# A change to a kernel

A Trainium2 kernel in raw Bass. Each change is traced through the code before it is run; then its result is given, and at the end why.

## The inputs

From the reference program:

~~~python
D_MODEL = 1024
BATCH = 1
SEQ = 1024
DEPTH = 1
CHUNK = 64
QBLOCK = 128
MIX_WIDTH = D_MODEL
DIFF_HEADS = 4
DIFF_DH = 64
DIFF_VD = 2 * DIFF_DH
FOX_HEADS = 8
FOX_DH = 64
ROPE_THETA = 500000.0
ROPE_DIM = DIFF_DH // 4
D_FF = ((8 * D_MODEL // 3 + 255) // 256) * 256
EPS = 1e-5
NEG = -1e30
DIFF_QK_W = DIFF_HEADS * 2 * DIFF_DH
DIFF_V_W = DIFF_HEADS * DIFF_VD
FOX_W = FOX_HEADS * FOX_DH
PROJ_W = 2 * DIFF_QK_W + DIFF_V_W + 3 * FOX_W + FOX_HEADS
SPLITS = (DIFF_QK_W,
          2 * DIFF_QK_W,
          2 * DIFF_QK_W + DIFF_V_W,
          2 * DIFF_QK_W + DIFF_V_W + FOX_W,
          2 * DIFF_QK_W + DIFF_V_W + 2 * FOX_W,
          2 * DIFF_QK_W + DIFF_V_W + 3 * FOX_W)
MIX_WIDTH_2 = D_MODEL
CONV_A_WIDTH = D_MODEL // 4
CONV_A_K = 3
CONV_B_WIDTH = D_MODEL // 4
CONV_B_K = 31
SB_HEAD_DIM = 64
SB_HEADS = (MIX_WIDTH_2 - CONV_A_WIDTH - CONV_B_WIDTH) // SB_HEAD_DIM
SB_WIDTH = SB_HEADS * SB_HEAD_DIM
SB_BLOCK = 128
D_FF_2 = 4 * D_MODEL
def setup_inputs(seed=0):
    out = dict(first_inputs(seed))
    for name, value in second_inputs(seed + 1).items():
        if name != "x":
            out[name + "_2"] = value
    return out
def setup_inputs(seed=0):
    import zlib
    import numpy as np
    out = dict(_drawn_inputs(seed))
    spreads = {}
    factors = {'lam_q2': 2.773,
     'subln_g': 3.939,
     'norm2_g': 3.525,
     'g_attn_2': 3.025,
     'b_conv_b_2': 22.937,
     'ln_b_g_2': 64.0,
     'ln_b_b_2': 64.0,
     'g_ffn_2': 11.287,
     'g_final_2': 8.032}
    for name, (base, spread) in spreads.items():
        noise = np.random.default_rng([zlib.crc32(name.encode()), seed]).standard_normal(out[name].shape)
        drawn = base * np.exp(spread * noise) if base else spread * noise
        out[name] = __import__('jax').numpy.asarray(drawn.astype(out[name].dtype))
    for name, factor in factors.items():
        out[name] = (out[name] * factor).astype(out[name].dtype)
    return out
~~~

## The kernel

This version passes the check below. Parts that the changes do not touch are left out, as marked.

~~~python
import math
import numpy as np
import concourse.bass as bass
from concourse import mybir
F = mybir.dt.float32
R = mybir.dt.float32r
BF = mybir.dt.bfloat16
ALU = mybir.AluOpType
ACT = mybir.ActivationFunctionType
AX = mybir.AxisListType.X
S = 1024
EPS1 = 1e-5
EPS2 = 1e-6
LN_EPS = 1e-5
LAM_INIT = 0.8 - 0.6 * math.exp(-0.0)
V_G1, V_G2, V_GF, V_GA, V_GFF, V_GFIN = 0, 8, 16, 24, 32, 40
V_SUB, V_BF, V_SGN = 48, 49, 50
V_CA, V_CB, V_BCB, V_LNG, V_LNB, V_LAM = 51, 57, 119, 121, 123, 125
NV = 129
C_ID, C_PERM, C_COS, C_SIN, C_SEL, C_MASK = 0, 128, 256, 1280, 2304, 3328
NC = C_MASK + 3 * 512
DIFF, FOX, STICK = 0, 1, 2
class Token:
    def __init__(self, sem, value=None):
        self.sem, self.value, self.needed = sem, value, False
class Queue:
    def __init__(self, sem):
        self.sem, self.items = sem, []
    def wait(self, *tokens):
        for t in tokens:
            if t is not None:
                t.needed = True
                self.items.append((None, t))
    def do(self, fn):
        t = Token(self.sem)
        self.items.append((fn, t))
        return t
    def after(self):
        self.wait([t for f, t in self.items if f is not None][-1])
        return self
    def matmul(self, *a, **k):
        return self.do(lambda e: e.matmul(*a, **k))
    def transpose(self, *a, **k):
        return self.do(lambda e: e.transpose(*a, **k))
    def activation(self, *a, **k):
        return self.do(lambda e: e.activation(*a, **k))
    def tensor_tensor(self, *a, **k):
        return self.do(lambda e: e.tensor_tensor(*a, **k))
    def tensor_scalar(self, *a, **k):
        return self.do(lambda e: e.tensor_scalar(*a, **k))
    def scalar_tensor_tensor(self, *a, **k):
        return self.do(lambda e: e.scalar_tensor_tensor(*a, **k))
    def tensor_tensor_scan(self, *a, **k):
        return self.do(lambda e: e.tensor_tensor_scan(*a, **k))
    def tensor_copy(self, *a, **k):
        return self.do(lambda e: e.tensor_copy(*a, **k))
    def reduce_max(self, *a, **k):
        return self.do(lambda e: e.reduce_max(*a, **k))
    def reciprocal(self, *a, **k):
        return self.do(lambda e: e.reciprocal(*a, **k))
    def memset(self, *a, **k):
        return self.do(lambda e: e.memset(*a, **k))
    def count(self):
        n = 0
        for fn, t in self.items:
            if fn is not None and t.needed and t.value is None:
                n += 1
                t.value = n
    def emit(self, eng):
        seen = {}
        for fn, t in self.items:
            if fn is None:
                key = id(t.sem)
                if seen.get(key, 0) < t.value:
                    eng.wait_ge(t.sem, t.value)
                    seen[key] = t.value
            else:
                ins = fn(eng)
                if t.needed and t.sem is self.sem:
                    ins.then_inc(t.sem, 1)
def program(nc, args, out, ctx):
    sem = lambda name: ctx.enter_context(nc.semaphore(name))
    PE, DV, AC, SP, PL = (Queue(sem(n)) for n in ("s_pe", "s_dve", "s_act", "s_sp", "s_pool"))
    base = 16512
    place = {}
    def at(name, shape, dt, offset):
        return nc.alloc_sbuf_tensor_at(name, shape, dt, offset=offset)
    def new(name, shape, dt, size):
        nonlocal base
        off = base
        n = 1
        for d in shape[1:]:
            n *= d
        assert n * (2 if dt == BF else 4) <= size
        base += (size + 31) // 32 * 32
        place[name] = off
        return at(name, shape, dt, off)
    RG = [new(f"R{i}", [128, 2, 8, S], R, 65536) for i in range(2)]
    XF = new("X", [128, 8, S], F, 32768)
    x0 = place["X"]
    Pb = at("Pb", [128, 2, 2, S], F, x0)
    PT = at("PT", [128, 2, 2, 512], R, x0 + 16384)
    TABF = at("TABF", [128, 2, S], F, x0 + 24576)
    TABR = at("TABR", [128, 2, S], R, x0 + 24576)
    raw = new("raw", [128, 3, 512], F, 6144)
    wh = new("wh", [128, 4, 512], R, 8192)
    wl = new("wl", [128, 4, 512], R, 8192)
    rstd = new("rstd", [128, S], F, 4096)
    P2 = new("P2", [128, 1032], F, 4128)
    mix = new("mix", [128, S], F, 4096)
    stage = new("stage", [128, 4, 512], F, 8192)
    ident = new("ident", [128, 128], F, 512)
    identb = new("identb", [128, 128], BF, 256)
    ones = new("ones", [128, 128], F, 512)
    perm = new("perm", [128, 128], F, 512)
    maskb = new("maskb", [128, 2, 256], BF, 1024)
    vec = new("vec", [128, NV + 3], F, (NV + 3) * 4)
    cq = new("cq", [128, 64], F, 256)
    sm = new("sm", [128, 32], F, 128)
    assert base <= 229368
    print('SPARE', 229368 - base)
    PS = ctx.enter_context(nc.psum_tensor("PS", [128, 8, 512], F))
    scr_mix = nc.dram_tensor("scr_mix", (8, 128, S), F, kind="Internal").ap()
    scr_x = nc.dram_tensor("scr_x", (8, 128, S), F, kind="Internal").ap()
    scr_ct = nc.dram_tensor("scr_ct", (128, S), F, kind="Internal").ap()
    v = lambda i: vec[:, i:i + 1]
    dma_sems = {}
    def dma(slot, dst, src, waits=(), q=None):
        q = q or SP
        if slot not in dma_sems:
            dma_sems[slot] = [sem("d_" + slot), 0, None]
        rec = dma_sems[slot]
        q.wait(*waits)
        if rec[2] is not None:
            q.wait(rec[2])
        rec[1] += 16
        t = Token(rec[0], rec[1])
        rec[2] = t
        q.do(lambda e, s=rec[0]: e.dma_start(dst, src).then_inc(s, 16))
        return t
    bank_free = [[] for _ in range(8)]
    def claim(b):
        PE.wait(*bank_free[b])
        bank_free[b] = []
    dense_banks = [0, 1, 2, 3, 4, 5, 6, 7]
    dense_at = [0]
    def next_bank():
        b = dense_banks[dense_at[0] % len(dense_banks)]
        dense_at[0] += 1
        claim(b)
        return b
    def side_bank():
        b = dense_banks[dense_at[0] % len(dense_banks)]
        claim(b)
        return b
    stage_free = [[] for _ in range(4)]
    stage_at = [0]
    def next_stage(q):
        while stage_free[stage_at[0] % 4] is None:
            stage_at[0] += 1
            assert any(x is not None for x in stage_free)
        i = stage_at[0] % 4
        stage_at[0] += 1
        q.wait(*stage_free[i])
        stage_free[i] = None
        return i, stage[:, i, :]
    t_vec = dma("vec", vec[:, 0:NV], args["vecs"])
    cst = args["cst"]
    t_id = dma("c0", ident[:, :], cst[:, C_ID:C_ID + 128])
    t_pm = dma("c1", perm[:, :], cst[:, C_PERM:C_PERM + 128])
    DV.wait(t_id)
    t_idb = DV.tensor_copy(identb[:, :], ident[:, :])
    t_ones = DV.memset(ones[:, :], 1.0)
    def load_mask(kind, waits):
        i, st = next_stage(SP)
        t = dma(f"st{i}", st, cst[:, C_MASK + 512 * kind:C_MASK + 512 * kind + 512])
        DV.wait(t, *waits)
        t = DV.tensor_copy(maskb[:, :, :].rearrange("p a b -> p (a b)"), st)
        stage_free[i] = [t]
        return t
    plan = []
# ... lines 182 to 186 left out
    def plan_tile(name, e, k0, nk):
        for k in range(k0, k0 + nk, 4):
            plan.append((name, e, k, min(4, k0 + nk - k)))
    def load_piece():
        n = n_load[0]
        if n >= len(plan) or n >= n_split[0] + 3:
            return
        n_load[0] += 1
        name, e, k, m = plan[n]
        slot = n % 3
        t = dma(f"raw{slot}", raw[:, slot, 0:m * 128].rearrange("p (k c) -> p k c", c=128),
                args[name][e, :, k:k + m, :], waits=[raw_free[slot]])
        pieces.append([t, None, None])
    lo_queue = [PL]
    def split_piece():
        n = n_split[0]
# ... lines 203 to 211 left out
        lo_queue[0].wait(th)
        tl = lo_queue[0].tensor_tensor(wl[:, h, 0:m], raw[:, slot, 0:m], wh[:, h, 0:m].bitcast(F), ALU.subtract)
        raw_free[slot] = tl
        pieces[n][1], pieces[n][2] = th, tl
        while n_load[0] < min(len(plan), n_split[0] + 3):
            load_piece()
    used = [0]
    def dense(name, e, k0, nk, src, evac, src_ready=None, s0=0):
# ... lines 220 to 223 left out
        for half in range(2):
            b = next_bank()
            cols = slice(512 * half, 512 * half + 512)
            last = None
            for k in range(nk):
                if half == 0 and k % 4 == 0:
# ... lines 230 to 238 left out
                PE.matmul(PS[:, b, :], wh[:, h, kc], sl, start=False, stop=False)
                last = PE.matmul(PS[:, b, :], wl[:, h, kc], sh, start=False, stop=(k == nk - 1))
                if half == 1 and (k % 4 == 3 or k == nk - 1):
                    hl_free[(first + k // 4) % 4] = last
                    if n_split[0] < min(len(plan), used[0] + 2 if k == nk - 1 else used[0] + 1):
                        split_piece()
                elif half == 0 and k == nk - 1 and n_split[0] < used[0] + 1:
                    split_piece()
                if k < nk - 1:
                    yield
            evac(half, b, last)
            yield
    def run(gen):
        for _ in gen:
            pass
    def rsqrt_of(acc, half, dim, eps, dst, waits, extra=None):
        cols = slice(512 * half, 512 * half + 512)
        b = side_bank()
        PE.wait(t_ones, *waits)
        tp = PE.matmul(PS[:, b, :], ones[:, :], acc[:, cols], start=True, stop=True)
        i, va = next_stage(DV)
        j, y = next_stage(AC)
        l, w = next_stage(AC)
        DV.wait(tp)
        if extra is None:
            t = DV.tensor_scalar(va, PS[:, b, :], 1.0 / dim, eps, ALU.mult, ALU.add)
# ... lines 265 to 269 left out
        AC.wait(t)
        AC.activation(y, va, ACT.Ln)
        ty = AC.after().activation(y, y, ACT.Exp, scale=-0.5)
        tw = AC.after().activation(w, y, ACT.Square)
        DV.wait(tw)
        DV.scalar_tensor_tensor(w, w, -0.5, va, ALU.mult, ALU.mult)
        t = DV.after().scalar_tensor_tensor(dst[:, cols], w, 1.5, y, ALU.add, ALU.mult)
        stage_free[i] = [t]
        stage_free[j] = [t]
        stage_free[l] = [t]
        return t
    plan_tile("w_fg", 0, 0, 8)
# ... lines 282 to 290 left out
    def ffn_plan(groups, up, down):
        t = 0
        for n in groups:
            for i in range(t, t + n):
                for w in up:
                    plan_tile(w, i, 0, 8)
            for e in range(8):
                plan_tile(down, e, t, n)
            t += n
    ffn_plan([8, 7, 7], ["w_gate", "w_up"], "w_down")
    CONV_TILES = [6, 8, 7, 9, 2, 4, 0, 3, 5, 1]
# ... lines 302 to 313 left out
    ready = [[] for _ in range(8)]
    acc = mix
    for e in range(8):
        tx = dma(f"x{e}", XF[:, e, :], args["xT"][e])
        if e == 0:
            AC.wait(tx)
# ... lines 320 to 324 left out
        AC.wait(t_vec)
        th = AC.activation(hsrc[:, 0, e, :], XF[:, e, :], ACT.Copy, scale=v(V_G1 + e))
        if e:
            PL.wait(t_sq)
            t_acc = PL.tensor_tensor(acc[:, :], acc[:, :], P2[:, 0:S], ALU.add)
        DV.wait(th)
        tl = DV.scalar_tensor_tensor(hsrc[:, 1, e, :], XF[:, e, :], v(V_G1 + e), hsrc[:, 0, e, :].bitcast(F), ALU.mult, ALU.subtract)
        ready[e] = [th, tl]
    x_dead = tl
    rstd_ready = []
    A_ = [Pb[:, i // 2, i % 2, :] for i in range(4)]
    def fg_evac(half, b, t):
        cols = slice(512 * half, 512 * half + 512)
        DV.wait(t, x_dead, *rstd_ready)
        bank_free[b] = [DV.tensor_tensor(A_[0][:, cols], PS[:, b, :], rstd[:, cols], ALU.mult)]
    gen = dense("w_fg", 0, 0, 8, hsrc, fg_evac, ready)
    for _ in range(7):
        next(gen)
    rstd_ready += [rsqrt_of(acc, h, S, EPS1, rstd, [t_acc]) for h in range(2)]
    run(gen)
    AC.wait(*bank_free[(dense_at[0] - 1) % 8])
    AC.activation(A_[1], A_[0], ACT.Abs, bias=v(V_BF))
    AC.after().activation(A_[1], A_[1], ACT.Exp, scale=-1.0)
    t = AC.after().activation(A_[1], A_[1], ACT.Ln, bias=1.0)
    DV.after().tensor_scalar(A_[2], A_[0], v(V_BF), 0.0, ALU.add, ALU.min)
    DV.wait(t)
    DV.after().tensor_tensor(A_[2], A_[2], A_[1], ALU.subtract)
    DV.memset(A_[0], 1.0)
    t_cum = DV.after().tensor_tensor_scan(A_[3], A_[0], A_[2], 0.0, ALU.mult, ALU.add)
    DV.after().tensor_scalar(A_[1], A_[3], v(V_SGN), None, ALU.mult)
    ctv = PT[:, 0, :, :].rearrange("p a b -> p (a b)")
    t = DV.after().tensor_copy(ctv, A_[1])
    t = DV.after().tensor_tensor(ctv[32:64, :], A_[1][32:64, :], ctv[32:64, :].bitcast(F), ALU.subtract)
    t_ct = dma("ct", scr_ct, ctv.bitcast(F), waits=[t])
    def cum_by_query():
        for half in range(2):
            b = side_bank()
            PE.wait(t_cum, t_id)
            for i in range(4):
                t = PE.transpose(
                    PS[:, b, 128 * i:128 * i + 128], A_[3][:, 512 * half + 128 * i:512 * half + 128 * i + 128], ident[:, :])
            DV.wait(t)
            t = DV.tensor_copy(
                cq[:, 32 * half:32 * half + 32].rearrange("p (t h) -> p t h", h=8),
                PS[:, b, :].rearrange("p (t c) -> p t c", c=128)[:, :, 0:8])
            bank_free[b] = [t]
        return t
    t_tab = dma("tab", TABF[:, :, :].rearrange("p a b -> p (a b)"), cst[:, C_COS:C_COS + 2 * S], waits=[x_dead])
    t_mask = load_mask(DIFF, [])
    lamc = sm[:, 0:1]
    DV.wait(t_vec)
    DV.tensor_tensor(sm[:, 2:4], vec[:, V_LAM:V_LAM + 2], vec[:, V_LAM + 2:V_LAM + 4], ALU.mult)
    g08 = DV.tensor_scalar(sm[:, 1:2], v(V_SUB), 1.0 - LAM_INIT, None, ALU.mult)
    b = side_bank()
    PE.wait(g08)
    t = PE.matmul(PS[:, b, 0:2], ones[:, :], sm[:, 2:4], start=True, stop=True)
    AC.wait(t)
    t = AC.activation(sm[:, 4:6], PS[:, b, 0:2], ACT.Exp)
    bank_free[b] = [t]
    DV.wait(t)
    DV.tensor_tensor(sm[:, 6:7], sm[:, 5:6], sm[:, 4:5], ALU.subtract)
    t_lam = DV.after().tensor_scalar(lamc, sm[:, 6:7], -LAM_INIT, None, ALU.add)
    class Unit:
        def __init__(self, kind, index, region, half):
            self.kind, self.index = kind, index
            r = region[:, :, :, :].rearrange("p a b s -> p (a b s)")[:, 8192 * half:8192 * half + 8192]
            part = lambda i: r[:, 2048 * i:2048 * i + 2048].rearrange("p (a s) -> p a s", a=2)
            self.QQ, self.KH, self.KL = part(0), part(1), part(2)
            self.V = r[:, 6144:8192].rearrange("p (t c) -> p t c", c=256)
            self.q, self.k, self.v = [], [], []
            self.qk_done = self.pv_done = None
    A0, B0 = slice(0, 64), slice(64, 128)
    def project(u, name, cols, src, prev, freed, src_ready=None):
        later = []
        for which in range(3):
            def split(half, i, st, td, which=which):
                cc = slice(512 * half, 512 * half + 512)
                hi, lo = (u.QQ, u.QQ) if which == 0 else (u.KH, u.KL)
                AC.wait(td, *freed)
                DV.wait(*freed)
                if prev is not None:
                    AC.wait(prev.qk_done)
                    DV.wait(prev.qk_done)
                AC.activation(hi[A0, 0, cc], st[A0, :], ACT.Copy)
                ta = AC.activation(hi[B0, 1, cc], st[B0, :], ACT.Copy)
                DV.wait(ta)
                if which == 0:
                    DV.tensor_tensor(lo[B0, 0, cc], st[A0, :], hi[A0, 0, cc].bitcast(F), ALU.subtract)
                    tl = DV.tensor_tensor(lo[A0, 1, cc], st[B0, :], hi[B0, 1, cc].bitcast(F), ALU.subtract)
                    u.q += [ta, tl]
                else:
                    DV.tensor_tensor(lo[A0, 0, cc], st[A0, :], hi[A0, 0, cc].bitcast(F), ALU.subtract)
                    tl = DV.tensor_tensor(lo[B0, 1, cc], st[B0, :], hi[B0, 1, cc].bitcast(F), ALU.subtract)
                    u.k += [dma(f"kh0{half}", u.KH[B0, 0, cc].bitcast(F), u.KH[A0, 0, cc].bitcast(F), waits=[ta]),
                            dma(f"kh1{half}", u.KH[A0, 1, cc].bitcast(F), u.KH[B0, 1, cc].bitcast(F), waits=[ta]),
                            dma(f"kl0{half}", u.KL[B0, 0, cc].bitcast(F), u.KL[A0, 0, cc].bitcast(F), waits=[tl]),
                            dma(f"kl1{half}", u.KL[A0, 1, cc].bitcast(F), u.KL[B0, 1, cc].bitcast(F), waits=[tl]), ta, tl]
                stage_free[i] = [ta, tl]
            def rotate(half, i, st, td, split=split):
                cc = slice(512 * half, 512 * half + 512)
                b = side_bank()
                PE.wait(td, t_pm)
                tp = PE.matmul(PS[:, b, :], perm[:, :], st, start=True, stop=True)
                j, s2 = next_stage(DV)
                DV.wait(t_tab, tp)
                DV.tensor_tensor(st, st, TABF[:, 0, cc], ALU.mult)
                tq = DV.tensor_tensor(s2, PS[:, b, :], TABF[:, 1, cc], ALU.mult)
                bank_free[b] = [tq]
                td = DV.after().tensor_tensor(st, st, s2, ALU.add)
                stage_free[j] = [td]
                u.rope_done = td
                split(half, i, st, td)
            def by_tokens(half, i, st, td):
                b = side_bank()
                PE.wait(td, t_id)
                for n in range(4):
                    tp = PE.transpose(PS[:, b, 128 * n:128 * n + 128], st[:, 128 * n:128 * n + 128], ident[:, :])
                stage_free[i] = [tp]
                tt = slice(4 * half, 4 * half + 4)
                AC.wait(tp, *freed)
                if prev is not None:
                    AC.wait(prev.pv_done)
                if u.kind == DIFF:
                    hi, lo = u.V[:, tt, 0:128], u.V[:, tt, 128:256]
                    ps = PS[:, b, :].rearrange("p (t c) -> p t c", c=128)
                else:
                    vv = u.V[:, tt, :].rearrange("p t (a x c) -> p t a x c", a=2, x=2)
                    hi, lo = vv[:, :, :, 0, :], vv[:, :, :, 1, :]
                    ps = PS[:, b, :].rearrange("p (t a c) -> p t a c", a=2, c=64)
                ta = AC.activation(hi, ps, ACT.Copy)
                DV.wait(ta)
                tl = DV.tensor_tensor(lo, ps, hi.bitcast(F), ALU.subtract)
                bank_free[b] = [ta, tl]
                u.v += [ta, tl]
            after = by_tokens if which == 2 else rotate if u.kind == DIFF else split
            def evac(half, b, t, after=after):
                cc = slice(512 * half, 512 * half + 512)
                i, st = next_stage(DV)
                DV.wait(t, *rstd_ready)
                td = DV.tensor_tensor(st, PS[:, b, :], rstd[:, cc], ALU.mult)
                bank_free[b] = [td]
                later.append([3, after, (half, i, st, td)])
            for _ in dense(name, cols[which], 0, 8, src, evac, src_ready if which == 0 else None):
                yield
                if later:
                    later[0][0] -= 1
                    if later[0][0] <= 0:
                        _, fn, a = later.pop(0)
                        fn(*a)
        for _ in range(2):
            yield
        for _, fn, a in later:
            fn(*a)
    class Attention:
        SB, TB, OB = [0, 2], 4, 5
        def __init__(self, freed, mask, bias):
            self.job = 0
            self.group = 0
            self.steps = []
            self.p_free = [list(freed), list(freed)]
            self.pt_free = [list(freed), list(freed)]
            self.pt_at = 0
            self.tail = None
            self.mix_free = list(freed)
            self.p2_free = list(freed)
            self.b_free = list(freed)
            self.freed = freed
            self.mask, self.bias = mask, bias
            self.spills = {}
        def scores(self, u, a, i):
# ... lines 495 to 499 left out
            PE.wait(*u.q, *u.k, *self.mask)
            q = u.QQ[:, a, 128 * i:128 * i + 128]
            S2 = PS[:, s:s + 2, :].rearrange("p a b -> p (a b)")
            for k0 in range(0, n, 512):
# ... lines 504 to 511 left out
                t = PE.matmul(S2[:, k0:k1], q, u.KL[:, a, k0:k1], start=False, stop=True)
            u.qk_done = t
            job = dict(u=u, a=a, i=i, n=n, s=s, S2=S2, t=t, slot=self.group % 2, no=self.job)
            self.job += 1
            return job
        def soft1(self, j):
# ... lines 518 to 521 left out
            if u.kind == STICK:
                AC.wait(j["t"], *self.p_free[j["slot"]])
                AC.activation(dst, S2[:, 0:n], ACT.Sigmoid, scale=0.125)
                bt = TABF[:, j["no"] % 2, 0:n]
                if j["no"] >= 2:
                    AC.wait(self.b_used[j["no"] % 2])
                t = AC.activation(bt, S2[:, 0:n], ACT.Sigmoid, scale=-0.125)
                bank_free[j["s"]] = [t]
                bank_free[j["s"] + 1] = [t]
                j["e"] = t
                return
            DV.wait(j["t"])
            tm = DV.reduce_max(sm[:, o:o + 1], S2[:, 0:n], AX)
            if u.kind == DIFF:
                t = DV.after().tensor_scalar(sm[:, o + 1:o + 2], sm[:, o:o + 1], -0.125, None, ALU.mult)
            else:
                h = 2 * u.index + j["a"]
                cqh = cq[:, 8 * j["i"] + h:8 * j["i"] + h + 1]
                DV.wait(t_cq)
                DV.after().scalar_tensor_tensor(sm[:, o + 2:o + 3], sm[:, o:o + 1], 0.125, cqh, ALU.mult, ALU.add)
                t = DV.after().tensor_tensor(sm[:, o + 1:o + 2], cqh, sm[:, o + 2:o + 3], ALU.subtract)
            second = u.kind == DIFF and j["a"] == 1
            if second:
# ... lines 545 to 548 left out
            AC.wait(t, tm)
            t = AC.activation(dst, S2[:, 0:n], ACT.Exp, bias=sm[:, o + 1:o + 2], scale=0.125, accum_out=sm[:, o + 3:o + 4])
            bank_free[j["s"]] = [t]
            bank_free[j["s"] + 1] = [t]
# ... lines 553 to 555 left out
        def soft2(self, j):
# ... lines 557 to 561 left out
            if u.kind == STICK:
                bt = TABF[:, j["no"] % 2, 0:n]
                w = P2[:, S - n:S]
                DV.wait(self.w_read)
                self.b_used[j["no"] % 2] = DV.tensor_tensor_scan(
                    w[:, ::-1], bt[:, ::-1], zeros_for(n), 1.0, ALU.mult, ALU.add)
                j["p"] = DV.after().tensor_tensor(dst, dst, P2[:, S - n + 1:S + 1], ALU.mult)
                self.w_read = j["p"]
                return
            DV.reciprocal(sm[:, o + 4:o + 5], sm[:, o + 3:o + 4])
            if u.kind == DIFF and j["a"] == 1:
                DV.wait(t_lam)
                DV.after().tensor_scalar(sm[:, o + 5:o + 6], sm[:, o + 4:o + 5], lamc, None, ALU.mult)
                t = DV.after().scalar_tensor_tensor(dst, P2[:, 0:n], sm[:, o + 5:o + 6], dst, ALU.mult, ALU.add)
                self.p2_free = [t]
            else:
                t = DV.after().tensor_scalar(dst, dst, sm[:, o + 4:o + 5], None, ALU.mult)
            j["p"] = t
        held = None
        def group_steps(self, u, a, c, jobs, slot, last):
# ... lines 582 to 605 left out
            for kp in range(c + 1):
# ... lines 607 to 616 left out
                x = self.pt_at % 2
                self.pt_at += 1
                AC.wait(t, *self.pt_free[x])
                ta = AC.activation(PT[:, x, 0, :], PS[:, self.TB, :], ACT.Copy)
                DV.wait(ta)
                tl = DV.tensor_tensor(PT[:, x, 1, :], PS[:, self.TB, :], PT[:, x, 0, :].bitcast(F), ALU.subtract)
                bank_free[self.TB] = [ta, tl]
                if pending is not None:
                    pv(*pending)
                pending = (kp, (x, ta, tl))
                yield
            t = pv(*pending)
            qc = slice(256 * c, 256 * c + 256)
            if u.kind == DIFF:
                DV.wait(t, *self.mix_free)
                t = DV.tensor_copy(mix[:, qc], PS[:, self.OB, 0:256])
                bank_free[self.OB] = [t]
            else:
                i, st = next_stage(AC)
                AC.wait(t)
                ta = AC.activation(st[0:64, 0:256], PS[64:128, self.OB, 0:256], ACT.Copy)
                DV.wait(ta, *self.mix_free)
                t = DV.tensor_tensor(mix[64 * a:64 * a + 64, qc], PS[0:64, self.OB, 0:256], st[0:64, 0:256], ALU.add)
                bank_free[self.OB] = [ta, t]
                stage_free[i] = [t]
            if not last:
                return
            row = u.index + (0 if u.kind == DIFF else 4)
            if u.kind == DIFF:
                yield
                for half in range(2):
                    cc = slice(512 * half, 512 * half + 512)
                    i, sq = next_stage(AC)
                    AC.wait(t)
                    ts = AC.activation(sq, mix[:, cc], ACT.Square)
                    yield
                    b = self.OB
                    claim(b)
                    PE.wait(ts, t_ones)
                    tp = PE.matmul(PS[:, b, :], ones[:, :], sq, start=True, stop=True)
                    stage_free[i] = [tp]
                    yield
                    i, va = next_stage(DV)
                    j, y = next_stage(AC)
                    DV.wait(tp)
                    tv = DV.tensor_scalar(va, PS[:, b, :], 1.0 / 128, EPS1, ALU.mult, ALU.add)
                    bank_free[b] = [tv]
                    AC.wait(tv)
                    AC.activation(y, va, ACT.Ln)
                    ty = AC.after().activation(y, y, ACT.Exp, scale=-0.5)
                    yield
                    DV.wait(ty)
                    DV.scalar_tensor_tensor(va, va, -0.5, y, ALU.mult, ALU.mult)
                    DV.after().tensor_tensor(va, va, y, ALU.mult)
                    DV.after().scalar_tensor_tensor(va, va, 1.5, y, ALU.add, ALU.mult)
                    DV.wait(g08)
                    tn = DV.after().scalar_tensor_tensor(mix[:, cc], mix[:, cc], sm[:, 1:2], va, ALU.mult, ALU.mult)
                    for z in (i, j):
                        stage_free[z] = [tn]
                    yield
                t = tn
            td = dma("mix", scr_mix[row], mix[:, :], waits=[t])
            self.mix_free = [td]
            self.spills[row] = td
        def advance(self):
            if self.steps:
                st = self.steps[0]
                st[1] = max(1, st[1] - 1)
                try:
                    next(st[0])
                except StopIteration:
                    self.steps.pop(0)
        def settle(self):
            if self.held is not None:
                self.soft2(self.held)
                self.held = None
        def unit(self, u, fill, per_slot):
            groups = [(0, c) for c in range(4)] if u.kind == DIFF else [(0, c) for c in range(4)] + [(1, c) for c in (3, 2, 1, 0)]
            for gi, (a, c) in enumerate(groups):
                while len(self.steps) > 1:
                    self.advance()
                slot = self.group % 2
                todo = [(x, i) for i in (2 * c, 2 * c + 1) for x in ((0, 1) if u.kind == DIFF else (a,))]
                jobs = []
                for k, (x, i) in enumerate(todo):
                    j = self.scores(u, x, i)
                    self.settle()
                    self.soft1(j)
                    left = sum(st[1] for st in self.steps)
                    n_adv = -(-left // (len(todo) - k))
                    spare = per_slot
                    for z in range(n_adv):
                        f = max(1, spare // (n_adv + 1 - z))
                        fill(f)
                        spare -= f
                        self.advance()
                    fill(max(0, spare))
                    self.held = j
                    jobs.append(j)
                last = gi == len(groups) - 1
                if u.kind == DIFF:
                    n = c + 2 + (9 if last else 0)
                else:
                    n = c + 2
                self.steps.append([self.group_steps(u, a, c, jobs, slot, last), n])
                self.group += 1
        def finish(self, fill, n):
            self.settle()
            while self.steps:
                self.advance()
                fill(n)
    zcol = vec[:, NV:NV + 1]
    t_zero = DV.memset(vec[:, NV:NV + 3], 0.0)
    def zeros_for(n):
        return zcol.broadcast_to([128, n])
    def filler(gens):
        gens = list(gens)
        def fill(n):
            while n > 0 and gens:
                try:
                    next(gens[0])
                    n -= 1
                except StopIteration:
                    gens.pop(0)
        return fill, gens
    def attend(att, units, names, src, freed, start, after):
        for n, u in enumerate(units):
            gens = []
            if n + 1 < len(units):
                prev = units[n - 1] if n else None
                gens = [project(units[n + 1], names[n + 1][0], names[n + 1][1], src, prev, freed)]
            else:
                gens = after()
            if start.get(n):
                start[n](att)
            fill, left = filler(gens)
            att.unit(u, fill, 3)
            while left:
                fill(1)
        return att
    names1 = [("w_in", (u, 4 + u, 8 + u)) for u in range(4)] + [("w_in", (12 + u, 16 + u, 20 + u)) for u in range(4)]
    units1 = [Unit(DIFF, u, RG[1], u % 2) for u in range(4)] + [Unit(FOX, u, RG[1], u % 2) for u in range(4)]
    gen = project(units1[0], *names1[0], RG[0], None, [])
    for _ in range(20):
        next(gen)
    t_cq = cum_by_query()
    run(gen)
    dense_banks[:] = [6, 7]
    def fox_start(att):
        att.settle()
        t1 = dma("tab", TABR[:, 0, :].bitcast(F), scr_ct, waits=[units1[3].rope_done, t_ct])
        t2 = dma("sel", P2[:, 0:S], cst[:, C_SEL:C_SEL + S], waits=att.p2_free)
        AC.wait(t2, units1[3].rope_done)
        t3 = AC.activation(TABR[:, 1, :], P2[:, 0:S], ACT.Copy)
        att.bias = [t1, t3]
        att.p2_free = [t3]
        att.mask = [load_mask(FOX, [units1[3].qk_done])]
    last_pe_dense = lambda: [t for f, t in PE.items if f is not None][-1]
    def load_row(r, dst, att, ready, freed):
        for half in range(2):
            cc = slice(512 * half, 512 * half + 512)
            i, st = next_stage(SP)
            t = dma(f"st{i}", st, scr_mix[r][:, cc], waits=[att.spills[r]])
            AC.wait(t, *freed)
            ta = AC.activation(dst[:, 0, r, cc], st, ACT.Copy)
            DV.wait(ta)
            tl = DV.tensor_tensor(dst[:, 1, r, cc], st, dst[:, 0, r, cc].bitcast(F), ALU.subtract)
            stage_free[i] = [ta, tl]
            ready[r] += [ta, tl]
    def first_pass(name, att, src, ready, xsrc, xwait, XP, before, xp_done):
        freed = [last_pe_dense()]
        loaded = [0]
        for e in range(8):
            def evac(half, b, t, e=e):
                cc = slice(512 * half, 512 * half + 512)
                i, st = next_stage(SP)
                tx = dma(f"st{i}", st, xsrc[e][:, cc], waits=xwait)
                DV.wait(t, tx, before.qk_done, before.pv_done)
                td = DV.tensor_tensor(XP[:, e, cc], PS[:, b, :], st, ALU.add)
                bank_free[b] = [td]
                stage_free[i] = [td]
                xp_done[e].append(td)
            gen = dense(name, e, 0, 7, src, evac, ready if e == 0 else None)
            if e == 0:
                for k in range(7):
                    while loaded[0] < min(k + 3, 7):
                        while loaded[0] not in att.spills:
                            att.advance()
                        load_row(loaded[0], src, att, ready, freed)
                        loaded[0] += 1
                    next(gen)
                    yield
            yield from gen
    mix_ready = [[] for _ in range(8)]
    xp_done = [[] for _ in range(8)]
    att1 = Attention([x_dead, t_cq, t_ct], [t_mask], [])
    XP1 = at("XP1", [128, 8, S], F, place["R1"])
    attend(att1, units1, names1, RG[0], [], {4: fox_start},
           lambda: [first_pass("w_out", att1, RG[0], mix_ready, args["xT"], [], XP1, units1[6], xp_done)])
    att1.finish(lambda n: None, 0)
    load_row(7, RG[0], att1, mix_ready, [])
    def post_x(e, g_col, dst, acc, first, g2_col=None, acc2=None):
        tx = post_x.last
        AC.wait(*tx)
        if e == 0:
# ... lines 822 to 824 left out
        else:
            AC.wait(post_x.acc)
            ts = AC.activation(P2[:, 0:S], XF[:, e, :], ACT.Square)
            PL.wait(ts, post_x.acc)
            post_x.acc = PL.tensor_tensor(acc[:, :], acc[:, :], P2[:, 0:S], ALU.add)
        if acc2 is not None:
            if e == 0:
                post_x.acc2 = AC.activation(acc2[:, :], XF[:, e, :], ACT.Square, scale=v(g2_col + e))
            else:
                acc1 = post_x.acc
                AC.wait(post_x.acc)
                ts = AC.activation(P2[:, 0:S], XF[:, e, :], ACT.Square, scale=v(g2_col + e))
                DV.wait(ts, post_x.acc2)
                post_x.acc = post_x.acc2 = DV.tensor_tensor(acc2[:, :], acc2[:, :], P2[:, 0:S], ALU.add)
                post_x.acc1 = acc1
        if dst is None:
            return []
        AC.wait(*first)
        ta = AC.activation(dst[:, 0, e, :], XF[:, e, :], ACT.Copy, scale=g_col(e))
        DV.wait(ta)
        tl = DV.scalar_tensor_tensor(dst[:, 1, e, :], XF[:, e, :], g_col(e), dst[:, 0, e, :].bitcast(F), ALU.mult, ALU.subtract)
        return [ta, tl]
    def second_pass(name, src, src_ready, XP, xp_done, dst, g_col, freed):
        ready = [[] for _ in range(8)]
        for e in range(8):
            done = []
            def evac(half, b, t, e=e, done=done):
                cc = slice(512 * half, 512 * half + 512)
                DV.wait(t, *xp_done[e], *freed)
                td = DV.tensor_tensor(XF[:, e, cc], PS[:, b, :], XP[:, e, cc], ALU.add)
                bank_free[b] = [td]
                done.append(td)
# ... lines 857 to 861 left out
    freed = [last_pe_dense()] + att1.mix_free + att1.p2_free
    g2 = lambda e: v(V_G2 + e)
    h_ready = second_pass("w_out", RG[0], mix_ready, XP1, xp_done, RG[1], g2, freed)
    def make_rstd(dim, eps, acc_t):
        ts = [rsqrt_of(mix, h, dim, eps, rstd, [acc_t] + rstd_ready) for h in range(2)]
        rstd_ready[:] = ts
# ... lines 868 to 878 left out
                def evac(half, b, t, e=e, done=done):
                    cc = slice(512 * half, 512 * half + 512)
                    DV.wait(t)
                    td = DV.tensor_tensor(XF[:, e, cc], PS[:, b, :], XF[:, e, cc], ALU.add)
                    bank_free[b] = [td]
                    done.append(td)
# ... lines 885 to 889 left out
    rs_made = [False]
    def swiglu(t, i, src, src_ready, hid, hr, freed):
        gs = []
        def evac_g(half, b, tk):
            cc = slice(512 * half, 512 * half + 512)
            k, st = next_stage(DV)
            DV.wait(tk, *rstd_ready)
            td = DV.tensor_tensor(st, PS[:, b, :], rstd[:, cc], ALU.mult)
            bank_free[b] = [td]
            AC.wait(td)
            ta = AC.activation(st, st, ACT.Silu)
            gs.append((k, st, ta))
        def evac_u(half, b, tk):
# ... lines 903 to 910 left out
            stage_free[g] = [tm]
            AC.wait(tm, *freed)
            th = AC.activation(hid[:, 0, i, cc], st, ACT.Copy)
            DV.wait(th)
# ... lines 915 to 929 left out
    def post1(e, done):
        post_x.last = done
        ready2[e] = post_x(e, lambda e: gfa[:, e:e + 1], RG[1], mix, rstd_ready + [t_gfa, up_last(), ] if e == 0 else [], V_GF, rstd)
    def up_last():
        return [t for f, t in DV.items if f is not None][-1]
# ... lines 935 to 938 left out
    def second_norm():
        tr1 = [rsqrt_of(mix, h, S, EPS1, r1, [t_a1, t_a2]) for h in range(2)]
        def extra(va, ps, cols):
            DV.wait(*tr1)
            DV.tensor_tensor(va, ps, r1[:, cols], ALU.mult)
            return DV.after().tensor_tensor(va, va, r1[:, cols], ALU.mult)
        tr2 = [rsqrt_of(rstd, h, S, EPS2, mix, [t_a2, *tr1], extra=extra) for h in range(2)]
        DV.wait(*tr2)
        rstd_ready[:] = [DV.tensor_tensor(rstd[:, :], mix[:, :], r1, ALU.mult)]
        return tr1
    def spill_x(e, tr1):
        DV.wait(*tr1, *ready2[7])
        tx = DV.scalar_tensor_tensor(XF[:, e, :], XF[:, e, :], v(V_GF + e), r1, ALU.mult, ALU.mult)
        x2_spill.append(dma(f"x{e}", scr_x[e], XF[:, e, :], waits=[tx]))
        return tx
    c0 = place["R0"] + 32768
    CV = [at(f"CV{i}", [128, 1056], F, c0 + 4224 * i) for i in range(7)]
# ... lines 956 to 959 left out
    PAD = 32
# ... lines 961 to 963 left out
    def conv_evac(fn):
        def evac(half, b, t):
            cc = slice(512 * half, 512 * half + 512)
            pc = slice(PAD + 512 * half, PAD + 512 * half + 512)
            DV.wait(t, *rstd_ready)
            fn(half, b, cc, pc)
        return evac
    lin_done = {}
    def ev_linear(dst_i, offset, key):
        def fn(half, b, cc, pc):
            o = PAD if offset else 0
            DV.wait(*cv_free[dst_i])
            t = DV.tensor_tensor(CV[dst_i][:, o + 512 * half:o + 512 * half + 512], PS[:, b, :], rstd[:, cc], ALU.mult)
            bank_free[b] = [t]
            lin_done[key] = t
        return conv_evac(fn)
    def ev_gate(dst_i):
        def fn(half, b, cc, pc):
            k, st = next_stage(DV)
            td = DV.tensor_tensor(st, PS[:, b, :], rstd[:, cc], ALU.mult)
            bank_free[b] = [td]
            AC.wait(td)
            ta = AC.activation(st, st, ACT.Sigmoid)
            DV.wait(ta)
            t = DV.tensor_tensor(CV[dst_i][:, pc], CV[dst_i][:, pc], st, ALU.mult)
            stage_free[k] = [t]
        return conv_evac(fn)
    def ev_times(dst_i, padded):
        def fn(half, b, cc, pc):
            k, st = next_stage(DV)
            DV.tensor_tensor(st, PS[:, b, :], rstd[:, cc], ALU.mult)
            t = DV.after().tensor_tensor(CV[dst_i][:, pc if padded else cc], CV[dst_i][:, pc if padded else cc], st, ALU.mult)
            bank_free[b] = [t]
            stage_free[k] = [t]
        return conv_evac(fn)
    spills2 = {}
    def taps(src, dst, n, col, bias=None, per=1):
        sh = lambda k: CV[src][:, PAD - (n - 1) + k:PAD - (n - 1) + k + S]
        if bias is None:
            DV.after().tensor_scalar(CV[dst][:, 0:S], sh(0), v(col), None, ALU.mult)
        else:
            DV.after().tensor_scalar(CV[dst][:, 0:S], sh(0), v(col), bias, ALU.mult, ALU.add)
        for k in range(1, n):
            DV.after().scalar_tensor_tensor(CV[dst][:, 0:S], sh(k), v(col + k), CV[dst][:, 0:S], ALU.mult, ALU.add)
            if k % per == 0:
                yield
    def conv_layernorm():
        for half in range(2):
# ... lines 1012 to 1026 left out
        ta = AC.activation(CV[6][:, 0:S], CV[3][:, 0:S], ACT.Square)
# ... lines 1028 to 1030 left out
        tn = [rsqrt_of(CV[6], h, 256, LN_EPS, CV[5], [ts]) for h in range(2)]
        yield
        for c in range(2):
            DV.wait(*tn)
            t = DV.after().scalar_tensor_tensor(CV[2 + c][:, 0:S], CV[2 + c][:, 0:S], v(V_LNG + c), CV[5][:, 0:S], ALU.mult, ALU.mult)
            AC.wait(t)
            ta = AC.activation(CV[2 + c][:, 0:S], CV[2 + c][:, 0:S], ACT.Silu, bias=v(V_LNB + c))
            spills2[2 + c] = dma(f"cv{c}", scr_mix[2 + c], CV[2 + c][:, 0:S], waits=[ta])
            yield
    def conv_a(c):
        yield from taps(4, 5, 3, V_CA + 3 * c, per=2)
    units2 = [Unit(STICK, u, RG[0], u % 2) for u in range(4)]
    names2 = [("w_in2", (10 + u, 14 + u, 18 + u)) for u in range(4)]
    def conv_tiles():
        side = []
        count = [0]
        def beside(gen):
            for _ in gen:
                count[0] += 1
                if side and count[0] % 2 == 0:
                    try:
                        next(side[0])
                    except StopIteration:
                        side.pop(0)
                yield
        def tile(n, evac):
            yield from beside(dense("w_in2", CONV_TILES[n], 0, 8, RG[1], evac, ready2 if n == 0 else None))
# ... lines 1058 to 1063 left out
        for c in range(2):
# ... lines 1065 to 1070 left out
            t = [t for f, t in DV.items if f is not None][-1]
            spills2[c] = dma(f"cva{c}", scr_mix[c], CV[5][:, 0:S], waits=[t])
            cv_free[5] = [spills2[c]]
        def rest():
            DV.wait(*cv_free[5])
            AC.wait(*cv_free[5])
            yield from conv_layernorm()
# ... lines 1078 to 1111 left out
    freed = [last_pe_dense()] + att2.mix_free + att2.p2_free + [x for x in att2.b_used]
    gff = lambda e: v(V_GFF + e)
    h_ready = second_pass("w_out2", RG[1], mix_ready2, XP2, xp_done2, RG[0], gff, freed)
    def relu2(t, i, src, src_ready, hid, hr, freed):
        def evac(half, b, tk):
            cc = slice(512 * half, 512 * half + 512)
# ... lines 1118 to 1122 left out
            AC.activation(st, st, ACT.Square)
            AC.wait(*freed)
            th = AC.after().activation(hid[:, 0, i, cc], st, ACT.Copy)
            DV.wait(th)
# ... lines 1127 to 1135 left out
    def post2(e, done):
        post_x.last = done
        post_x(e, None, None, mix, rstd_ready if e == 0 else [])
# ... lines 1139 to 1142 left out
    for half in range(2):
        cc = slice(512 * half, 512 * half + 512)
        for e in range(8):
            DV.wait(rstd_ready[half])
            t = DV.scalar_tensor_tensor(XF[:, e, cc], XF[:, e, cc], v(V_GFIN + e), rstd[:, cc], ALU.mult, ALU.mult)
            outs.append(dma(f"o{e}{half}", out[e][:, cc], XF[:, e, cc], waits=[t]))
    SP.wait(*outs)
    SP.wait(*[rec[2] for rec in dma_sems.values()])
# ... lines 1151 to 1154 left out
    def _(e):
        SP.emit(e)
    @block.tensor
    def _(e):
        PE.emit(e)
    @block.vector
    def _(e):
        DV.emit(e)
    @block.scalar
    def _(e):
        AC.emit(e)
    @block.gpsimd
    def _(e):
        PL.emit(e)
# ... lines 1169 to 1195 left out
def kernel(**inputs):
# ... lines 1197 to 1200 left out
    def tiles(w):
        k, e = w.shape
        return np.ascontiguousarray(w.reshape(k // 128, 128, e // 128, 128).transpose(2, 1, 0, 3))
# ... lines 1204 to 1223 left out
        cc = slice(128 * c, 128 * c + 128)
# ... lines 1225 to 1234 left out
    args = {k: nc.dram_tensor(k + "_dram", x.shape, F, kind="ExternalInput").ap() for k, x in arrays.items()}
    out = nc.dram_tensor("out_0_dram", (8, 128, S), F, kind="ExternalOutput").ap()
# ... lines 1237 to 1241 left out
~~~

## The check

Each version is built for the chip and then run in the instruction-level simulator with its race detector on. The run must end, and the outputs must be finite and agree with the reference within bounds. A version can fail by a data race, a semaphore race, a deadlock, NaN or inf, wrong values, a read of memory that it has not written, or a refusal by the build. The simulator fills memory that was never written with NaN and refuses most reads of bytes that still belong to an earlier tile. The race detector takes semaphore waits and drains, with what follows from them, as order. Queue order serves between TensorE's matmuls and transposes, except in the row-tile case below; on another engine it does not order a compute instruction's write after an earlier compute instruction's read, whatever the distance. It also counts as data races, when nothing orders them, two engines on one PSUM bank and 32-partition quadrant, reads included; two matmuls from different row tiles of one tiling mode into one bank and quadrant; and two Pool instructions in which different Q7 cores both read or both write the same 16 partitions, the cores being counted from each operand's start partition. A wait on an engine's compute instruction covers its earlier compute instructions. Most reads of SBUF or PSUM bytes last written under another tensor's name are refused, padding included.

## Change 1, to the kernel above

~~~diff
--- before.py
+++ after.py
@@ -109,6 +109,7 @@
     P2 = new("P2", [128, 1032], F, 4128)
     mix = new("mix", [128, S], F, 4096)
     stage = new("stage", [128, 4, 512], F, 8192)
+    stage_r = at("stage_r", [128, 4, 512], R, place["stage"])
     ident = new("ident", [128, 128], F, 512)
     identb = new("identb", [128, 128], BF, 256)
     ones = new("ones", [128, 128], F, 512)
@@ -118,7 +119,6 @@
     cq = new("cq", [128, 64], F, 256)
     sm = new("sm", [128, 32], F, 128)
     assert base <= 229368
-    print('SPARE', 229368 - base)
     PS = ctx.enter_context(nc.psum_tensor("PS", [128, 8, 512], F))
     scr_mix = nc.dram_tensor("scr_mix", (8, 128, S), F, kind="Internal").ap()
     scr_x = nc.dram_tensor("scr_x", (8, 128, S), F, kind="Internal").ap()
@@ -394,6 +394,11 @@
             self.q, self.k, self.v = [], [], []
             self.qk_done = self.pv_done = None
     A0, B0 = slice(0, 64), slice(64, 128)
+    def halves(dst_a, dst_b, st, hi, cc):
+        PL.after().tensor_tensor(dst_a, st[A0, :], hi[A0, 0, cc].bitcast(F), ALU.subtract)
+        t = PL.after().tensor_tensor(dst_b, st[B0, :], hi[B0, 1, cc].bitcast(F), ALU.subtract)
+        PL.after()
+        return t
     def project(u, name, cols, src, prev, freed, src_ready=None):
         later = []
         for which in range(3):
@@ -401,20 +406,23 @@
                 cc = slice(512 * half, 512 * half + 512)
                 hi, lo = (u.QQ, u.QQ) if which == 0 else (u.KH, u.KL)
                 AC.wait(td, *freed)
-                DV.wait(*freed)
+                PL.wait(*freed)
                 if prev is not None:
                     AC.wait(prev.qk_done)
-                    DV.wait(prev.qk_done)
+                    PL.wait(prev.qk_done)
                 AC.activation(hi[A0, 0, cc], st[A0, :], ACT.Copy)
                 ta = AC.activation(hi[B0, 1, cc], st[B0, :], ACT.Copy)
-                DV.wait(ta)
+                PL.wait(ta)
                 if which == 0:
-                    DV.tensor_tensor(lo[B0, 0, cc], st[A0, :], hi[A0, 0, cc].bitcast(F), ALU.subtract)
-                    tl = DV.tensor_tensor(lo[A0, 1, cc], st[B0, :], hi[B0, 1, cc].bitcast(F), ALU.subtract)
-                    u.q += [ta, tl]
+                    sr = stage_r[:, i, :]
+                    tl = halves(sr[A0, :], sr[B0, :], st, hi, cc)
+                    moved = [dma(f"ql0{half}", u.QQ[B0, 0, cc].bitcast(F), sr[A0, :].bitcast(F), waits=[tl]),
+                             dma(f"ql1{half}", u.QQ[A0, 1, cc].bitcast(F), sr[B0, :].bitcast(F), waits=[tl])]
+                    u.q += [ta, *moved]
+                    stage_free[i] = [ta, *moved]
+                    return
                 else:
-                    DV.tensor_tensor(lo[A0, 0, cc], st[A0, :], hi[A0, 0, cc].bitcast(F), ALU.subtract)
-                    tl = DV.tensor_tensor(lo[B0, 1, cc], st[B0, :], hi[B0, 1, cc].bitcast(F), ALU.subtract)
+                    tl = halves(lo[A0, 0, cc], lo[B0, 1, cc], st, hi, cc)
                     u.k += [dma(f"kh0{half}", u.KH[B0, 0, cc].bitcast(F), u.KH[A0, 0, cc].bitcast(F), waits=[ta]),
                             dma(f"kh1{half}", u.KH[A0, 1, cc].bitcast(F), u.KH[B0, 1, cc].bitcast(F), waits=[ta]),
                             dma(f"kl0{half}", u.KL[B0, 0, cc].bitcast(F), u.KL[A0, 0, cc].bitcast(F), waits=[tl]),
@@ -426,11 +434,13 @@
                 PE.wait(td, t_pm)
                 tp = PE.matmul(PS[:, b, :], perm[:, :], st, start=True, stop=True)
                 j, s2 = next_stage(DV)
+                PL.wait(t_tab, tp)
+                PL.tensor_tensor(st, st, TABF[:, 0, cc], ALU.mult)
                 DV.wait(t_tab, tp)
-                DV.tensor_tensor(st, st, TABF[:, 0, cc], ALU.mult)
                 tq = DV.tensor_tensor(s2, PS[:, b, :], TABF[:, 1, cc], ALU.mult)
                 bank_free[b] = [tq]
-                td = DV.after().tensor_tensor(st, st, s2, ALU.add)
+                PL.after().wait(tq)
+                td = PL.tensor_tensor(st, st, s2, ALU.add)
                 stage_free[j] = [td]
                 u.rope_done = td
                 split(half, i, st, td)
@@ -659,18 +669,18 @@
                     i, va = next_stage(DV)
                     j, y = next_stage(AC)
                     DV.wait(tp)
-                    tv = DV.tensor_scalar(va, PS[:, b, :], 1.0 / 128, EPS1, ALU.mult, ALU.add)
+                    tv = DV.tensor_scalar(va, PS[:, b, :], -0.5 / 128, -0.5 * EPS1, ALU.mult, ALU.add)
                     bank_free[b] = [tv]
                     AC.wait(tv)
-                    AC.activation(y, va, ACT.Ln)
+                    AC.activation(y, va, ACT.Ln, scale=-2.0)
                     ty = AC.after().activation(y, y, ACT.Exp, scale=-0.5)
-                    yield
-                    DV.wait(ty)
-                    DV.scalar_tensor_tensor(va, va, -0.5, y, ALU.mult, ALU.mult)
-                    DV.after().tensor_tensor(va, va, y, ALU.mult)
-                    DV.after().scalar_tensor_tensor(va, va, 1.5, y, ALU.add, ALU.mult)
-                    DV.wait(g08)
-                    tn = DV.after().scalar_tensor_tensor(mix[:, cc], mix[:, cc], sm[:, 1:2], va, ALU.mult, ALU.mult)
+                    PL.wait(ty)
+                    PL.tensor_tensor(va, va, y, ALU.mult)
+                    PL.after().tensor_tensor(va, va, y, ALU.mult)
+                    PL.wait(g08)
+                    PL.after().tensor_scalar(va, va, 1.5, sm[:, 1:2], ALU.add, ALU.mult)
+                    PL.after().tensor_tensor(va, va, y, ALU.mult)
+                    tn = PL.after().tensor_tensor(mix[:, cc], mix[:, cc], va, ALU.mult)
                     for z in (i, j):
                         stage_free[z] = [tn]
                     yield
@@ -715,7 +725,7 @@
                     jobs.append(j)
                 last = gi == len(groups) - 1
                 if u.kind == DIFF:
-                    n = c + 2 + (9 if last else 0)
+                    n = c + 2 + (7 if last else 0)
                 else:
                     n = c + 2
                 self.steps.append([self.group_steps(u, a, c, jobs, slot, last), n])
~~~

### Trace

1. Hunks in diff order.
 - `stage_r`: a second name, dtype R, over the bytes of `stage`. No new space.
 - The `SPARE` print is removed.
 - `halves`: two Pool subtracts, on partitions 0-63 and 64-127, with `PL.after()` before, between and behind.
 - `split`: the low parts move from DV to PL. For `which == 0` the result goes into `stage_r` slot i, then by DMA on new slots `ql00`, `ql01`, `ql10`, `ql11` into QQ.
 - `rotate`: the cosine product and final sum move to PL; the sine product stays on DV because it reads PSUM.
 - DIFF tail: DV computes -0.5·(mean+eps), AC takes `Ln` with scale -2, and PL does the Newton step and writes `mix`. One yield per half goes.
 - Step count: 9 becomes 7.

2. Are the Q arrangements still right? Formerly `lo[B0, 0]` = st[A0] - hi[A0,0] and `lo[A0, 1]` = st[B0] - hi[B0,1]. Now `sr[A0]` holds the first difference and `ql0` sends it to `QQ[B0, 0, cc]`; `sr[B0]` holds the second and `ql1` sends it to `QQ[A0, 1, cc]`. Shapes are [64,512] on both sides, F against F by bitcast. Same data, same places. For K, `lo[A0,0]` and `lo[B0,1]` of KL have the former operands.

3. The in-place write under two names: `halves(sr[A0, :], sr[B0, :], st, hi, cc)` reads `stage` and writes the same bytes as `stage_r`. The first instruction reads st[A0], last written as `stage` (by DV in evac, or by PL in rotate). The second reads st[B0], which the first did not touch. The DMAs read `sr`, written under that name. AC also reads st, but `PL.wait(ta)` puts both AC copies before the overwrite. Later users of slot i write it as `stage` before reading: whole rows in evac and `s2`, and `st[0:64, 0:256]` written and read with the same extent in the FOX step. No read under the wrong name among the printed users; rsqrt_of and others are partly left out, but their printed lines write whole rows.

4. Slot release: `stage_free[i] = [ta, *moved]`. Slot reuse waits for both DMAs at 16-count values on their own semaphores, and `moved` follows `tl`. The early `return` skips only the old assignment. Each ql slot repeats once per unit; `dma` makes SP wait on `rec[2]` first, so no two increments overlap on one semaphore. Four more semaphores leave the 256 far away.

5. Pool cores. Does an instruction starting at partition 64 clash with full-width ones? Counted from the operand start, core 0 serves 64-79 there, whereas core 4 serves them in a 128-partition instruction. The Trainium skill's GPSIMD page says consecutive Pool instructions are no barrier between cores and a completion wait is needed.
 - Trip: rotate's sum (full width), then `PL.after()` waits on it, A0 subtract, `PL.after()`, B0 subtract, `PL.after()`. The next Pool item, whether a `wl` subtract from `split_piece` or another rotate, sits behind that last wait.
 - `after` marks the token needed, so `count` gives it a value and `emit` writes the wait unless that value or a larger one was seen already.
 - All other printed Pool work is full width from partition 0. Ordered at both edges.

6. Removed waits: DV lost `freed`, `prev.qk_done` and `ta`. Who wrote after them?
 - KL[A0,0] and KL[B0,1] are now written by PL, which has all three waits.
 - QQ low parts are written by DMAs waiting on `tl`, behind the same PL waits.
 - In `by_tokens`, DV writes V after `ta`, and AC waited `freed` and `prev.pv_done` there.
 - AC overwriting hi for the next occupant waits `prev.qk_done`. PE waited `*u.q, *u.k`, which contain `moved` and `tl`, so PL's reads of hi are finished.
 - For units2 in R0, half 1 lies over CV buffers. KL spans bytes 16384-24576 of that half, over the end of CV3, CV4 and part of CV5. The list given as `freed` is in left-out lines. PL waits the same list that AC and DV waited; the printed end of `conv_layernorm` spills CV2 and CV3 after DV's last CV5 read, so a wait on those spills would cover DV. Whether the list holds them is not visible, so nothing is charged here.

7. Rotate, first trip (half 0). DV evac writes st (`td`); PE waits `td` and finishes `tp`; PL waits `t_tab, tp`, then multiplies st in place. The write follows both DV's write and PE's read. DV writes s2 after claiming slot j on its own queue. `PL.after().wait(tq)` orders PL's own product and DV's s2 before the sum. `stage_free[j] = [td]` is now a PL token, placed after the read of s2. `bank_free[b] = [tq]` still covers the only PSUM reader. PL touches only SBUF.
 - `rope_done` gates the overwrite of TABF in `fox_start`. It is the last PL sum, behind PL's table reads and, through `tq`, DV's. Covers the last trip too.

8. DIFF tail arithmetic, with x = mean+eps: va = -0.5x; y = exp(-0.5·ln(-2·va)) = x^-0.5. PL: va·y, va·y again gives -0.5xy²; (+1.5)·g08; ·y; mix·va. That equals mix·g08·y·(1.5-0.5xy²), the former value. The log's argument stays positive.

9. DIFF tail order. `PL.wait(ty)` carries DV's va (through `AC.wait(tv)`), AC's reads, the bank read and AC's Square of mix (`ts` to `tp` to `tv`). Each dependent PL instruction has `after()`. `PL.wait(g08)` precedes the read of sm[:, 1:2], an SBUF [128,1] fp32 scalar, which is also DV-written under `sm`. `tensor_scalar(va, va, 1.5, sm[:, 1:2], ...)` mixes an immediate and a pointer, the pointer on SBUF; no printed hardware rule refuses it, though the skill does not list Pool's `tensor_scalar` forms. The mix DMA waits the second `tn`, which covers the first; `mix_free` then guards DV.

10. Yields: one, then three per half, total 1 + 6 = 7, matching `(7 if last else 0)`. va and y slots are no longer held across a yield, so slot pressure in `next_stage` falls.

11. Could the queues deadlock? Every new wait names a token already created when it is appended, so waits form no cycle in program order. PL carrying `wl` splits behind rope work costs time only.

12. Weighing: no fault found. The riskiest access is the partition-64 Pool subtract with in-place output under `stage_r`; the surrounding `PL.after()` calls and `stage_free[i] = [ta, *moved]` close it. Remaining doubt lies in the unseen `freed` list and Pool operand rules. The forecast is a pass.

Verdict before the run: it passes the check (chance of passing: 82 in 100).

### Result

The version passed the check.

## Why change 1 passed

A near version failed with a data race:

~~~text
RaceCondition: Serialization hazard (Pool instruction with Q7 core 0 reading SBUF partitions 64-79 then Pool instruction with Q7 core 4 reading SBUF partitions 64-79): the earlier instruction is Pool instruction #21 and engine Pool is only synchronized with Pool instructions through #19 when the current instruction issues; two Q7 cores both reading, or both writing, the same 16 SBUF partitions at the same time can corrupt data and hang the Pool engine (seen on trn2 hardware). Make the Pool engine wait for the earlier instruction's completion before it issues the current one.
Earlier instruction:
[cut]
~~~

From that version to this one (the hunks that bear on the fault; 2 others are left out):

~~~diff
--- before.py
+++ after.py
@@ -395,4 +395,9 @@
             self.qk_done = self.pv_done = None
     A0, B0 = slice(0, 64), slice(64, 128)
+    def halves(dst_a, dst_b, st, hi, cc):
+        PL.after().tensor_tensor(dst_a, st[A0, :], hi[A0, 0, cc].bitcast(F), ALU.subtract)
+        t = PL.after().tensor_tensor(dst_b, st[B0, :], hi[B0, 1, cc].bitcast(F), ALU.subtract)
+        PL.after()
+        return t
     def project(u, name, cols, src, prev, freed, src_ready=None):
         later = []
@@ -410,10 +415,13 @@
                 PL.wait(ta)
                 if which == 0:
-                    PL.tensor_tensor(lo[B0, 0, cc], st[A0, :], hi[A0, 0, cc].bitcast(F), ALU.subtract)
-                    tl = PL.tensor_tensor(lo[A0, 1, cc], st[B0, :], hi[B0, 1, cc].bitcast(F), ALU.subtract)
-                    u.q += [ta, tl]
+                    sr = stage_r[:, i, :]
+                    tl = halves(sr[A0, :], sr[B0, :], st, hi, cc)
+                    moved = [dma(f"ql0{half}", u.QQ[B0, 0, cc].bitcast(F), sr[A0, :].bitcast(F), waits=[tl]),
+                             dma(f"ql1{half}", u.QQ[A0, 1, cc].bitcast(F), sr[B0, :].bitcast(F), waits=[tl])]
+                    u.q += [ta, *moved]
+                    stage_free[i] = [ta, *moved]
+                    return
                 else:
-                    PL.tensor_tensor(lo[A0, 0, cc], st[A0, :], hi[A0, 0, cc].bitcast(F), ALU.subtract)
-                    tl = PL.tensor_tensor(lo[B0, 1, cc], st[B0, :], hi[B0, 1, cc].bitcast(F), ALU.subtract)
+                    tl = halves(lo[A0, 0, cc], lo[B0, 1, cc], st, hi, cc)
                     u.k += [dma(f"kh0{half}", u.KH[B0, 0, cc].bitcast(F), u.KH[A0, 0, cc].bitcast(F), waits=[ta]),
                             dma(f"kh1{half}", u.KH[A0, 1, cc].bitcast(F), u.KH[B0, 1, cc].bitcast(F), waits=[ta]),
~~~

The weak place is the Pool subtract on partitions 64-127 beside full-width Pool work. Cores are counted from each operand's start partition, so an operand starting at 64 has core 0 on 64-79, while a full-width one has core 4 there. The rule comes from the message: two cores that both read, or both write, the same 16 partitions need the earlier instruction's completion first.

In the near version `split` issued its two `PL.tensor_tensor` subtracts bare. The message reports core 0 reading 64-79 in #21, then core 4 reading 64-79, with Pool synchronized only through #19. Likely #21 is a subtract reading `st[B0, :]` and the later one a full-width rope or `wl` operation; the cut message does not name them.

Here `halves` ends with a bare `PL.after()`, which puts a wait on that subtract before anything later on the queue. The two `PL.after().tensor_tensor` lines order the other edge, full-width work before the B0 subtract. The query subtracts also no longer cross partitions: they write `sr[A0, :]` and `sr[B0, :]`, and the `ql0`/`ql1` DMAs move the result into `QQ`. Whether the waits alone would have cured the near version was not run.

On a chip. No chip run of this version is shown, and a pass in the simulator leaves that open.

The trace in hindsight. Step 5 decided it: it asked how cores are counted at start 64 and closed both edges with the waits in `halves`, the last one covering the near version's race. Recounted: 1 + 6 = 7 yields, four `ql` semaphores, KL at 16384-24576. One detail of step 6 is wrong, without harm to its conclusion: only the CV3 spill follows DV's last CV5 read, because the loop issues the CV2 spill after its first pass, before the second pass reads CV5 again. Step 6 left the `freed` list of the second units open because its lines are not printed, and step 9 leaned partly on no printed rule refusing Pool's `tensor_scalar` with an immediate and a pointer. The pass settles both for the checker only.

To carry over. When Vector work on partitions 64-127 moves to Pool beside full-width Pool instructions, check for a completion wait on both sides of each instruction that starts at partition 64, including before whatever comes next on the queue.
